# A change to a kernel

A Trainium2 kernel in raw Bass. Each change is traced through the code before it is run; then its result is given, and at the end why.

## The inputs

From the reference program:

~~~python
D_MODEL = 1024
BATCH = 1
SEQ = 512
DEPTH = 1
N_HEADS_A = 8
HEAD_DIM = 64
Q_RANK = 256
KV_RANK = 128
N_IDX_HEADS = 8
IDX_DIM = 64
TOPK_MAX = 256
Q_BLOCK = 128
REL_BUCKETS = 32
REL_MAX_DIST = 128
CONV_CH = 256
CONV_WIDTH = 3
N_MEM = 256
N_MEM_HEADS = 4
MIX_A = N_HEADS_A * HEAD_DIM
MIX_C = N_MEM_HEADS * HEAD_DIM
MIX_WIDTH = MIX_A + CONV_CH + MIX_C
IN_SIZES = (Q_RANK, KV_RANK, IDX_DIM, N_IDX_HEADS, CONV_CH, CONV_CH, CONV_CH, MIX_C)
IN_COLS = Q_RANK + KV_RANK + IDX_DIM + N_IDX_HEADS + 3 * CONV_CH + MIX_C
N_EXPERTS = 64
N_GROUPS = 8
TOPK_GROUPS = 4
TOP_K = 8
D_EXPERT = 256
ROUTED_SCALE = 2.5
MOE_BLOCK = 256
ALPHA = (2.0 * DEPTH) ** 0.25
BETA = (8.0 * DEPTH) ** -0.25
LN_EPS = 1e-5
RMS_EPS = 1e-6
kernel_name = 'hybrid_dsa_shortconv_memxattn_moe_deepnorm'
_drawn_inputs = setup_inputs
def setup_inputs(seed: int = 0) -> dict:
    key = jax.random.key(seed)
    ks = iter(jax.random.split(key, 32))
    L = DEPTH
    def nrm(shape, fan_in, scale=1.0):
        return jax.random.normal(next(ks), shape, jnp.float32) * (scale * fan_in ** -0.5)
    def gain(shape):
        return 1.0 + 0.05 * jax.random.normal(next(ks), shape, jnp.float32)
    def small(shape, s):
        return s * jax.random.normal(next(ks), shape, jnp.float32)
    return {
        'x': jax.random.normal(next(ks), (BATCH, SEQ, D_MODEL), jnp.float32),
        'mem': jax.random.normal(next(ks), (BATCH, N_MEM, D_MODEL), jnp.float32),
        'w_in': nrm((L, D_MODEL, IN_COLS), D_MODEL),
        'q_norm_g': gain((L, Q_RANK)),
        'kv_norm_g': gain((L, KV_RANK)),
        'w_uq': nrm((L, Q_RANK, N_HEADS_A, HEAD_DIM), Q_RANK),
        'w_uk': nrm((L, KV_RANK, N_HEADS_A, HEAD_DIM), KV_RANK),
        'w_uv': nrm((L, KV_RANK, N_HEADS_A, HEAD_DIM), KV_RANK, BETA),
        'w_qidx': nrm((L, Q_RANK, N_IDX_HEADS, IDX_DIM), Q_RANK),
        'rel_bias': small((REL_BUCKETS, N_HEADS_A), 0.5),
        'conv_w': nrm((L, CONV_WIDTH, CONV_CH), CONV_WIDTH),
        'w_mem_k': nrm((L, D_MODEL, MIX_C), D_MODEL),
        'w_mem_v': nrm((L, D_MODEL, MIX_C), D_MODEL, BETA),
        'w_out': nrm((L, MIX_WIDTH, D_MODEL), MIX_WIDTH, BETA),
        'ln1_g': gain((L, D_MODEL)),
        'ln1_b': small((L, D_MODEL), 0.02),
        'w_router': nrm((L, D_MODEL, N_EXPERTS), D_MODEL),
        'router_bias': small((L, N_EXPERTS), 0.01),
        'w_e_gate': nrm((L, N_EXPERTS, D_MODEL, D_EXPERT), D_MODEL),
        'w_e_up': nrm((L, N_EXPERTS, D_MODEL, D_EXPERT), D_MODEL),
        'w_e_down': nrm((L, N_EXPERTS, D_EXPERT, D_MODEL), D_EXPERT, BETA),
        'w_s_gate': nrm((L, D_MODEL, D_EXPERT), D_MODEL),
        'w_s_up': nrm((L, D_MODEL, D_EXPERT), D_MODEL),
        'w_s_down': nrm((L, D_EXPERT, D_MODEL), D_EXPERT, BETA),
        'ln2_g': gain((L, D_MODEL)),
        'ln2_b': small((L, D_MODEL), 0.02),
    }
def setup_inputs(seed=0):
    import zlib
    import numpy as np
    out = dict(_drawn_inputs(seed))
    spreads = {}
    factors = {'kv_norm_g': 3.637, 'ln2_b': 2.812}
    for name, (base, spread) in spreads.items():
        noise = np.random.default_rng([zlib.crc32(name.encode()), seed]).standard_normal(out[name].shape)
        drawn = base * np.exp(spread * noise) if base else spread * noise
        out[name] = jnp.asarray(drawn.astype(out[name].dtype))
    for name, factor in factors.items():
        out[name] = (out[name] * factor).astype(out[name].dtype)
    return out
~~~

## The kernel

This version passes the check below. Parts that the changes do not touch are left out, as marked.

~~~python
import math
from contextlib import ExitStack
import concourse.bass as bass
import numpy as np
from concourse import mybir
F32 = mybir.dt.float32
BF16 = mybir.dt.bfloat16
U32 = mybir.dt.uint32
I32 = mybir.dt.int32
ALU = mybir.AluOpType
ACT = mybir.ActivationFunctionType
AX = mybir.AxisListType
P = 128
T, D = 512, 1024
TB = T // P
DK = D // P
M = 256
MB = M // P
QR, KVR, IDX, NI = 256, 128, 64, 8
H, HD = 8, 64
CC = 256
MH = 4
TOKEN_COLS = QR + KVR + IDX + NI
IN_COLS = TOKEN_COLS + 3 * CC + MH * HD
TOPK = min(256, T // 4)
BUCKETS, MAX_DIST = 32, 128
E, G, TOPG, TOPE = 64, 8, 4, 8
EG = E // G
FE = 256
CAP = 128
ROUNDS = T // CAP
SLOTS = 4
AHEAD = 4
UNROLL = 8
SKEW = 640
ALPHA = 2.0 ** 0.25
LN_EPS, RMS_EPS = 1e-5, 1e-6
NEG = -3.0e38
TAKEN = -3.3e38
MIDWAY = -3.2e38
FAR = float(1 << 20)
HALF = T // 2
COLS = 5
KB = 1024
BASE = 16512
RING = 4
QBS = (3, 2, 1)
FILLS_S = (
# ... lines 49 to 62 left out
FILLS_V = (
# ... lines 64 to 73 left out
NO_S = {f: n for n, f in enumerate(FILLS_S)}
NO_V = {f: n for n, f in enumerate(FILLS_V)}
def bucket_table():
    n = np.arange(T)
    exact = BUCKETS // 2
    far = np.log(np.maximum(n, 1).astype(np.float32) / np.float32(exact)) / np.float32(math.log(MAX_DIST / exact))
    bucket = np.where(n < exact, n, np.minimum(exact + (far * np.float32(BUCKETS - exact)).astype(np.int32), BUCKETS - 1))
    table = np.zeros((BUCKETS, SKEW), np.float32)
    table[bucket, n + P - 1] = 1.0
    return table
def layer_kernel(nc, a, out):
    with ExitStack() as ctx:
        build(nc, ctx, a, out)
def build(nc, ctx, a, out):
    def at(name, kb, *shape, dt=F32):
        return nc.alloc_sbuf_tensor_at(name, [P, *shape], dt, offset=BASE + int(kb * KB))
    def sem(name):
        return ctx.enter_context(nc.semaphore(name))
    def dram(name, *shape):
        return nc.dram_tensor(name, shape, F32, kind="Internal").ap()
    w_in = at("w_in", 0, DK, IN_COLS)
    w_out = at("w_out_sb", 0, DK, D)
    g1 = at("g1", 32, D)
    b1 = at("b1", 36, D)
    w_rt = at("w_rt", 40, DK, E)
    xT = at("xT", 48, DK, T)
    qlT = at("qlT", 48, H, T)
    mem_sb = at("mem_sb", 64, MB, D)
    memT = at("memT", 72, DK, M)
    wmk = at("wmk", 80, DK, MH * HD)
    wmv = at("wmv", 88, DK, MH * HD)
    lm = at("lm", 64, TB, MH, M)
    pmT = at("pmT", 80, MB, MH, T)
    olT = at("olT", 64, H, T)
    X = at("X", 96, TB, D)
    w_uq = at("w_uq_sb", 112, 2, H * HD)
    w_qi = at("w_qi", 116, 2, NI * IDX)
    relu = at("relu", 120, 4, T)
    mixT = at("mixT", 112, DK, T)
    x1T = at("x1T", 128, DK, T)
    B = at("B", 128, H, T)
    sh_acc = at("sh_acc", 112, TB, D)
    qT = at("qT", 144, 4, T)
    qiT = at("qiT", 152, 4, T)
    qmT = at("qmT", 152, 2, T)
    lg = at("lg", 144, 2, 4, T)
    sel = at("sel", 160, 3, T)
    sh_w = at("sh_w", 144, 24 * KB // 4)
    proj = at("proj", 166, TB, QR + KVR)
    kk = at("kk", 172, TB, 2, IDX)
    gcT = at("gcT", 166, 2, T)
    gbT = at("gbT", 170, 2, T)
    u = at("u", 174, 2, T + 2)
    cv = at("cv", 178.125, 2, T)
    pT = at("pT", 168, 4, T)
    latT = at("latT", 182.5, 4, T)
    ckvn = at("ckvn", 190.5, TB, KVR)
    w_uk = at("w_uk_sb", 192.5, H * HD)
    w_uv = at("w_uv_sb", 194.5, H * HD)
    ukT = at("ukT", 196.5, 4, P)
    kmT = at("kmT", 198.5, 2, M)
    vm = at("vm", 200.5, MB, MH * HD)
    onehot = at("onehot", 200.5, SKEW)
    gq = at("gq", 196.5, QR)
    gkv = at("gkv", 197.5, KVR)
    rel = at("rel", 198, H)
    square = at("square", 178.5, QR)
    rv = at("rv", 178.5, SKEW)
    ident = at("ident", 203, P)
    causal = at("causal", 203.5, P)
    small = 204.0
    ss = at("ss", small, 2, TB)
    rms = at("rms", small + .03125, 2, TB)
    iw = at("iw", small + .0625, TB, NI)
    top8 = at("top8", small + .875, 3, 8)
    cw = at("cw", small + .21875, 2, 3)
    mmax = at("mmax", small + .25, TB, MH)
    msum = at("msum", small + .3125, TB, MH)
    amax = at("amax", small + .375, 2 * TB, 4)
    asum = at("asum", small + .5, 2 * TB, 4)
    bn = at("bn", small + .625, TB, 2, 6)
    mv = at("mv", small + .8125, TB, 2)
    rstd = at("rstd", small + .84375, TB)
    zeros = at("zeros", 205, 256)
    W = [at(f"W{s}", 24 * s, 24 * KB // 4) for s in range(SLOTS)]
    xg = [at(f"xg{i}", kb, D) for i, kb in enumerate((128, 132, 160, 164))]
    xgT = [at(f"xgT{i}", 136 + 4 * i, DK, CAP) for i in range(2)]
    y = [at(f"y{i}", 144 + 4 * i, D) for i in range(2)]
    oh = [at(f"oh{i}", 182.5 + i, TB, CAP, dt=BF16) for i in range(AHEAD)]
    h_sb = at("h_sb", 156, FE)
    sg = at("sg", 157, FE)
    hT = at("hT", 158, 2, CAP)
    sh_sg = at("sh_sg", 168, FE)
    sh_h = at("sh_h", 196.5, TB, FE)
    sh_hT = at("sh_hT", 200.5, 2, 2, P)
    sg_r = at("sg_r", 171, TB, E)
    sc = at("sc", 172, TB, E)
    rb = at("rb", 173, E)
    g8 = at("g8", 173.25, TB, G, 8)
    gs = at("gs", 174.25, TB, G)
    gtop = at("gtop", 174.375, TB, 8)
    gidx = at("gidx", 174.5, TB, 8, dt=U32)
    gif = at("gif", 174.625, TB, 8)
    gcmp = at("gcmp", 175, TB, G, TOPG)
    gmask = at("gmask", 175.5, TB, G)
    etop = at("etop", 175.625, TB, 8)
    cand = at("cand", 176, TB, E)
    taken = at("taken", 177, TB, E)
    wts = at("wts", 178, TB, E)
    wsum = at("wsum", 179, TB)
    wrec = at("wrec", 179.03125, TB)
    posm = at("posm", 179.5, TB, E)
    tri = at("tri", 190.5, P, dt=BF16)
    ones = at("ones", 190.75, P, dt=BF16)
    took = at("took", 191, TB, E, dt=BF16)
    iota_c = at("iota_c", 191.5, CAP)
    tok = at("tok", 192, TB)
    giota = at("giota", 192.0625, G)
    cnt = at("cnt", 192.125, 1)
# ... lines 193 to 206 left out
    bank = [ctx.enter_context(nc.psum_tensor(f"bank{i}", [P, 512], F32)) for i in range(8)]
    s_filled, s_emptied = sem("s_filled"), sem("s_emptied")
    v_filled, v_emptied = sem("v_filled"), sem("v_emptied")
    loaded = {n: sem(f"loaded_{n}") for n in (
        "x0", "x1", "x2", "x3", "w_tok", "w_chan", "mem", "wmk", "wmv", "uq", "qi", "uk", "uv", "bucket",
        "rel", "gq", "gkv", "cw", "bias", "w_out", "g1", "b1", "rt", "rb", "sh", "g2", "b2")}
    y_cleared = sem("y_cleared")
    bias_stored, x1_stored = sem("bias_stored"), sem("x1_stored")
    constants = sem("constants")
    squares = sem("squares")
# ... lines 217 to 221 left out
    conv = sem("conv")
# ... lines 223 to 252 left out
    def fill_s(pe, f):
        n = NO_S[f]
        if n >= RING:
            pe.wait_ge(s_emptied, n - RING + 1)
        return bank[n % RING]
    def fill_v(pe, f):
        n = NO_V[f]
        if n >= RING:
            pe.wait_ge(v_emptied, n - RING + 1)
        return bank[RING + n % RING]
    def full_s(act, f):
        act.wait_ge(s_filled, NO_S[f] + 1)
        return bank[NO_S[f] % RING]
    def full_v(dve, f):
        dve.wait_ge(v_filled, NO_V[f] + 1)
        return bank[RING + NO_V[f] % RING]
    def emptied_s(eng, f):
        eng.wait_ge(s_emptied, NO_S[f] + 1)
    def emptied_v(eng, f):
        eng.wait_ge(v_emptied, NO_V[f] + 1)
    def wait_dma(eng, name, n=1):
        eng.wait_ge(loaded[name], 16 * n)
    NORMED = 2 + 1 + 2 * TB
    def scores_until(q, h):
        return QBS.index(q) * (NI + 1) + h + 1
    def chosen_after(r, phase, n):
        return (2 * r + phase) * len(QBS) + n + 1
    CONV = 4
    UNIT = 4 + 1 + 1 + 4
    units = [(q, g) for q in range(TB) for g in range(2)]
    def att_steps(i, n):
        if n <= 5:
            return 5 * (i + 1) + (UNIT - 5) * max(i - 1, 0) - 5 + n
        return 5 * min(i + 2, len(units)) + (UNIT - 5) * i + n - 5
    LN = 2 + 1 + 1 + 1 + 2
    def weights(slot):
        return slot[:, 0:4096].rearrange("p (g k f) -> p g k f", g=2, k=DK), slot[:, 4096:6144].rearrange("p (k n) -> p k n", k=2)
    sh_gu, sh_d = weights(sh_w)
    Wgu, Wd = zip(*[weights(w) for w in W])
    w_rows = lambda ap: ap.rearrange("(p k) n -> p k n", p=P)
    FINAL = 1 + LN
    TAKEN_STEP = 1 + G + 1 + 1 + 1 + 1 + 1 + 1 + 1 + 1 + 1 + 1 + 1 + 1
    ROUTE = TAKEN_STEP + 1 + 3 + 3 + 5
    def slots4(b):
        return b[:, :].rearrange("p (k c) -> p k c", k=4)[:, :, 0:CAP]
    def slot_weight(buf):
        return w_slot[0:CAP, buf:buf + 1]
    def y_free(e, n):
        return (e - (n % 2)) * 8
    def run_experts(eng, step):
        for e in range(AHEAD):
            step(e, e, first=e == 0)
        with eng.Fori(0, (E - 2 * AHEAD) // UNROLL) as i:
            for n in range(AHEAD, AHEAD + UNROLL):
                step(i * UNROLL + n, n)
        for e in range(E - AHEAD, E):
            step(e, e % UNROLL, last=e == E - 1)
    block = ctx.enter_context(nc.Block())
    @block.sync
    def _(sp):
        x_rows = a["x"][0].rearrange("(b p) d -> p b d", p=P)
        win = w_rows(a["w_in"][0])
        for b in range(TB):
            if b == 2:
                sp.dma_start(w_in[:, :, 0:TOKEN_COLS], win[:, :, 0:TOKEN_COLS]).then_inc(loaded["w_tok"], 16)
            sp.dma_start(X[:, b, :], x_rows[:, b, :]).then_inc(loaded[f"x{b}"], 16)
        sp.dma_start(mem_sb[:, :, :], a["mem"][0].rearrange("(b p) d -> p b d", p=P)).then_inc(loaded["mem"], 16)
        sp.dma_start(wmk[:, :, :], w_rows(a["w_mem_k"][0])).then_inc(loaded["wmk"], 16)
        sp.dma_start(wmv[:, :, :], w_rows(a["w_mem_v"][0])).then_inc(loaded["wmv"], 16)
        sp.dma_start(w_in[:, :, TOKEN_COLS:], win[:, :, TOKEN_COLS:]).then_inc(loaded["w_chan"], 16)
        sp.wait_ge(s_filled, NO_S["gb", 1] + 1)
        sp.dma_start(w_out[:, :, :], a["w_out"][0].rearrange("(k p) n -> p k n", p=P)).then_inc(loaded["w_out"], 16)
        for name, dst, src in (("g1", g1, a["ln1_g"]), ("b1", b1, a["ln1_b"])):
            sp.dma_start(dst[:, :], src[0].partition_broadcast(P)).then_inc(loaded[name], 16)
        sp.dma_start(w_rt[:, :, :], w_rows(a["w_router"][0])).then_inc(loaded["rt"], 16)
        sp.wait_ge(s_filled, NO_S["ol", TB - 1, 1] + 1)
        sp.dma_start(sh_gu[:, 0, :, :], w_rows(a["w_s_gate"][0])).then_inc(loaded["sh"], 16)
        sp.dma_start(sh_gu[:, 1, :, :], w_rows(a["w_s_up"][0])).then_inc(loaded["sh"], 16)
        sp.dma_start(sh_d, w_rows(a["w_s_down"][0])).then_inc(loaded["sh"], 16)
        sp.dma_start(rb[:, :], a["router_bias"][0].partition_broadcast(P)).then_inc(loaded["rb"], 16)
        def row(t, e):
            return t[0][bass.ds(e, 1)].rearrange("e r n -> (e r) n")
        def load_e(e, s, done):
            sp.dma_start(Wgu[s][:, 0, :, :], w_rows(row(a["w_e_gate"], e))).then_inc(done, 16)
            sp.dma_start(Wgu[s][:, 1, :, :], w_rows(row(a["w_e_up"], e))).then_inc(done, 16)
            sp.dma_start(Wd[s], w_rows(row(a["w_e_down"], e))).then_inc(done, 16)
        sp.wait_ge(s_filled, NO_S["ya", 3] + 1)
        load_e(0, 2, w_loaded[2])
        load_e(1, 3, w_loaded[3])
        x1_rows = x1_dram.rearrange("(b p) d -> p b d", p=P)
        for b in range(TB):
            sp.wait_ge(ln1, LN * (b + 1))
            sp.dma_start(x1_rows[:, b, :], X[:, b, :]).then_inc(x1_stored, 16)
        sp.wait_ge(s_filled, NO_S["rt", TB - 1] + 1)
        load_e(2, 0, w_loaded[0])
        load_e(3, 1, w_loaded[1])
        sp.wait_ge(v_filled, NO_V["yd", TB - 1, 1] + 1)
        for name, dst, src in (("g2", g2, a["ln2_g"]), ("b2", b2, a["ln2_b"])):
            sp.dma_start(dst[:, :], src[0].partition_broadcast(P)).then_inc(loaded[name], 16)
        with sp.Fori(1, E // SLOTS) as i:
            for n in range(SLOTS):
                sp.wait_ge(down_summed, (i * SLOTS + (n + 1 - SLOTS)) * 2)
                load_e(i * SLOTS + n, (n + 2) % SLOTS, w_loaded[(n + 2) % SLOTS])
        def load_rows(i):
            for b in range(TB):
                sp.dma_start(yr[i][:, b, :], y_dram[i][b * P:(b + 1) * P, :]).then_inc(rows_loaded[i][b], 16)
        sp.wait_ge(scattered[0], 16 * (E // 2))
        load_rows(0)
        sp.wait_ge(scattered[1], 16 * (E // 2))
        sp.wait_ge(over["shift"], 1)
        most = sp.value_load(cnt_i[0:1, 0:1], min_val=0, max_val=T)
        with sp.If(most > CAP):
            with sp.Fori(1, ROUNDS) as r:
                with sp.Fori(0, E) as e:
                    n = (r - 1) * E + e
                    sp.wait_ge(over["oh"], n + 1)
                    load_e(e, 0, over["w"])
            sp.wait_ge(over["sc"], 16 * (ROUNDS - 1) * E)
        load_rows(1)
        out_rows = out[0].rearrange("(b p) d -> p b d", p=P)
        for b in range(TB):
            sp.wait_ge(summed, TB + FINAL * (b + 1))
            sp.dma_start(out_rows[:, b, :], sh_acc[:, b, :]).then_inc(stored, 16)
        sp.wait_ge(stored, 16 * TB)
    @block.gpsimd
    def _(pool):
        pool.memset(ident[:, :], 0.0).then_inc(constants, 1)
        pool.memset(causal[:, :], 0.0).then_inc(constants, 1)
        pool.wait_ge(constants, 2)
        pool.affine_select(out=ident[:, :], in_=ident[:, :], compare_op=ALU.not_equal, fill=1.0,
                           base=0, pattern=[[-1, P]], channel_multiplier=1).then_inc(constants, 1)
        pool.affine_select(out=causal[:, :], in_=causal[:, :], compare_op=ALU.is_ge, fill=NEG,
                           base=0, pattern=[[-1, P]], channel_multiplier=1).then_inc(constants, 1)
        emptied_v(pool, ("bias", 1))
        pool.dma_start(bias_dram, rv[0:H, :]).then_inc(bias_stored, 16)
        pool.wait_ge(bias_stored, 16)
        skewed = bass.AP(bias_dram.tensor, 0, [[1, P], [SKEW, H], [1, T]])
        pool.dma_start(B[:, :, :], skewed).then_inc(loaded["bias"], 16)
        pool.memset(zeros[:, :], 0.0).then_inc(constants, 1)
        pool.wait_ge(constants, 5)
        for i in range(2):
            for b in range(TB):
                pool.dma_start(y_dram[i][b * P:(b + 1) * P, :].rearrange("p (j c) -> p j c", j=4),
                               zeros[:, :].unsqueeze(1).to_broadcast([P, 4, 256])).then_inc(y_cleared, 16)
        pool.wait_ge(s_filled, NO_S["ol", TB - 1, 1] + 1)
        pool.memset(ones[:, :], 1.0).then_inc(tables, 1)
        pool.memset(tri[:, :], 1.0).then_inc(tables, 1)
        pool.wait_ge(tables, 2)
        pool.affine_select(out=tri[:, :], in_=tri[:, :], compare_op=ALU.is_gt, fill=0.0,
                           base=0, pattern=[[1, P]], channel_multiplier=-1).then_inc(tables, 1)
        pool.iota(iota_c[:, :], [[1, CAP]], base=0, channel_multiplier=0, allow_small_or_imprecise_dtypes=True).then_inc(tables, 1)
        pool.iota(tok[:, :], [[P, TB]], base=0, channel_multiplier=1, allow_small_or_imprecise_dtypes=True).then_inc(tables, 1)
        pool.iota(giota[:, :], [[1, G]], base=0, channel_multiplier=0, allow_small_or_imprecise_dtypes=True).then_inc(tables, 1)
        pool.wait_ge(v_filled, NO_V["gu", TB - 1] + 1)
        for i in range(2):
            pool.memset(xg[i][:, :], 0.0).then_inc(xg_clear, 1)
        pool.wait_ge(xg_clear, 2)
        pool.wait_ge(x1_stored, 16 * TB)
        last_token = pool.to_reg(T - 1)
        def gather(buf, ibuf, done):
            pool.sem_inc(pool_turns, 1)
            pool.indirect_dma_start(out=xg[buf][0:CAP, :], out_offset=None, in_=x1_dram[:, :],
                                    in_offset=bass.IndirectOffsetOnAxis(ap=idx_u[0:CAP, ibuf:ibuf + 1], axis=0),
                                    bounds_check=last_token, oob_is_err=False).then_inc(done, 16)
        def scatter(buf, ibuf, done):
            pool.sem_inc(pool_turns, 1)
            pool.indirect_dma_start(out=y_dram[buf][:, :], out_offset=bass.IndirectOffsetOnAxis(ap=idx_u[0:CAP, ibuf:ibuf + 1], axis=0),
                                    in_=y[buf][0:CAP, :], in_offset=None, bounds_check=last_token, oob_is_err=False,
                                    compute_op=ALU.add).then_inc(done, 16)
        def gather_e(e, n):
            if isinstance(e, int) and e < AHEAD:
                emptied_v(pool, ("slots",))
            else:
                pool.wait_ge(idx_made, (e - AHEAD + 1) * 2)
                pool.wait_ge(xgT_summed, e * 2 - 6)
            gather(n % 4, n % UNROLL, gathered[n % 4])
        def scatter_e(e, n, first=False):
            pool.wait_ge(y_s, e + 1)
            pool.wait_ge(y_v, e + 1)
            if not first:
                pool.wait_ge(scattered[n % 2], y_free(e, n))
            scatter(n % 2, n % UNROLL, scattered[n % 2])
        pool.wait_ge(y_cleared, 2 * TB * 16)
        for e in range(AHEAD):
            if e == 2:
                pool.wait_ge(v_filled, NO_V["yd", TB - 1, 1] + 1)
                for i in (2, 3):
                    pool.memset(xg[i][:, :], 0.0).then_inc(xg_clear, 1)
                pool.wait_ge(xg_clear, 4)
            gather_e(e, e)
        for e in range(AHEAD):
            gather_e(e + AHEAD, e + AHEAD)
            scatter_e(e, e, first=e < 2)
        with pool.Fori(0, (E - 2 * AHEAD) // UNROLL) as i:
            for n in range(AHEAD, AHEAD + UNROLL):
                gather_e(i * UNROLL + (n + AHEAD), n + AHEAD)
                scatter_e(i * UNROLL + n, n)
        for e in range(E - AHEAD, E):
            scatter_e(e, e)
        for i in range(2):
            pool.wait_ge(scattered[i], 16 * (E // 2))
        pool.wait_ge(over["shift"], 1)
        most = pool.value_load(cnt_i[0:1, 0:1], min_val=0, max_val=T)
        with pool.If(most > CAP):
            with pool.Fori(0, (ROUNDS - 1) * E) as n:
                pool.wait_ge(over["idx"], n * 2 + 2)
                gather(0, 0, over["gat"])
                pool.wait_ge(over["ys"], n + 1)
                pool.wait_ge(over["yv"], n + 1)
                scatter(1, 0, over["sc"])
                pool.wait_ge(over["sc"], n * 16 + 16)
    @block.scalar
    def _(act):
        def load(dst, src, name):
            act.dma_start(dst, src).then_inc(loaded[name], 16)
        load(onehot[0:BUCKETS, :], a["buckets"], "bucket")
        load(rel[0:BUCKETS, :], a["rel_bias"], "rel")
        load(w_uk[:, :], a["w_uk"][0].rearrange("c h d -> c (h d)"), "uk")
        load(gq[:, :], a["q_norm_g"][0].partition_broadcast(P), "gq")
        load(gkv[:, :], a["kv_norm_g"][0].partition_broadcast(P), "gkv")
        load(w_qi[:, :, :], a["w_qidx"][0].rearrange("(k p) h d -> p k (h d)", p=P), "qi")
        load(w_uq[:, :, :], a["w_uq"][0].rearrange("(k p) h d -> p k (h d)", p=P), "uq")
        load(w_uv[:, :], a["w_uv"][0].rearrange("c h d -> c (h d)"), "uv")
        for c in range(2):
            for j in range(3):
                load(cw[:, c, j:j + 1], a["conv_w"][0][j:j + 1, c * P:(c + 1) * P].rearrange("o p -> p o"), "cw")
        def empty(f, dst, scale=1.0, view=None):
            b = full_s(act, f)
            act.activation(dst, view(b) if view else b[:, :], ACT.Copy, scale=scale).then_inc(s_emptied, 1)
        four = lambda b: b[:, :].rearrange("p (k t) -> p k t", k=4)
        def x_half(b):
            empty(("xT", b, 0), xT[:, 0:4, b * P:(b + 1) * P], view=four)
        def mem_half(b):
            empty(("memT", b, 0), memT[:, 0:4, b * P:(b + 1) * P], view=four)
        def sum_squares(b):
            emptied_v(act, ("proj", b))
            for k, (lo, n) in enumerate(((0, QR), (QR, KVR))):
                if b or k:
                    act.wait_ge(squares, 2 * b + k)
                else:
                    emptied_v(act, ("proj", 0))
                    act.wait_ge(bias_stored, 16)
                act.activation(square[:, 0:n], proj[:, b, lo:lo + n], ACT.Square,
                               accum_out=ss[:, k, b:b + 1]).then_inc(squares, 1)
        x_half(0)
        x_half(1)
        x_half(2)
        sum_squares(0)
        x_half(3)
        sum_squares(1)
        mem_half(0)
        sum_squares(2)
        mem_half(1)
        sum_squares(3)
        act.wait_ge(normed, 2)
        act.activation(rms[:, :, :], rms[:, :, :], ACT.Sqrt).then_inc(squares, 1)
        for m in range(2):
            empty(("kmT", m), kmT[:, m, :], view=lambda b: b[:, 0:M])
        act.wait_ge(normed, NORMED)
        empty(("ukT",), ukT[:, :, :], view=four)
        for b in range(TB):
            empty(("cT", b), latT[:, :, b * P:(b + 1) * P], view=four)
        for m in range(4):
            empty(("qiT", m), qiT[:, m, :])
        for n, (q, h) in enumerate((q, h) for q in QBS for h in range(NI)):
            w = (q + 1) * P
            b = full_s(act, ("dot", q, h))
            if n >= 4:
                q0, h0 = QBS[(n - 4) // NI], (n - 4) % NI
                act.wait_ge(scored, scores_until(q0, h0))
            act.activation(relu[:, n % 4, 0:w], b[:, 0:w], ACT.Relu).then_inc(s_emptied, 1)
        for b in range(MB):
            empty(("vm", b), vm[:, b, :], view=lambda b: b[:, 0:MH * HD])
        for m in range(4):
            empty(("qT", m), qT[:, m, :])
        for m in range(2):
            empty(("qm", m), qmT[:, m, :], scale=HD ** -0.5)
        for b in range(TB):
            for j in range(2):
                empty(("ml", b, j), lm[:, b, 2 * j:2 * j + 2, :], view=lambda b: b[:, :].rearrange("p (i m) -> p i m", i=2))
        def mem_exps(b):
            act.wait_ge(mem_soft, 2 * (b + 1))
            for i in range(MH):
                act.activation(lm[:, b, i, :], lm[:, b, i, :], ACT.Exp, bias=mmax[:, b, i:i + 1],
                               accum_out=msum[:, b, i:i + 1]).then_inc(mem_exp, 1)
        for c in range(2):
            empty(("gc", c), gcT[:, c, :])
            empty(("gb", c), gbT[:, c, :])
            if c == 0:
                for b in range(TB):
                    mem_exps(b)
        for h in range(H):
            empty(("ql", h), qlT[:, h, :], scale=HD ** -0.5)
        def mem_outputs():
            for b in range(TB):
                for m in range(MB):
                    empty(("pmT", b, m), pmT[:, m, :, b * P:(b + 1) * P], view=four)
            act.wait_ge(scored, scores_until(QBS[-1], NI - 1))
            for j in range(2):
                empty(("yc", j), mixT[:, 6 + j, :])
        def att_exps(i):
            q, g = units[i]
            w = (q + 1) * P
            act.wait_ge(soft, att_steps(i, 5))
            for h in range(4):
                act.activation(lg[:, i % 2, h, 0:w], lg[:, i % 2, h, 0:w], ACT.Exp, bias=amax[:, i, h:h + 1],
                               accum_out=asum[:, i, h:h + 1]).then_inc(att_exp, 1)
# ... lines 560 to 573 left out
        def ln_root(b):
            act.wait_ge(ln1, LN * b + 4)
            act.activation(rstd[:, b:b + 1], rstd[:, b:b + 1], ACT.Sqrt).then_inc(root1, 1)
        def scores_of(b):
            empty(("x1T", b, 0), x1T[:, 0:4, b * P:(b + 1) * P], view=four)
            bk = full_s(act, ("rt", b))
            act.activation(sg_r[:, b, :], bk[:, 0:E], ACT.Sigmoid).then_inc(s_emptied, 1)
        def shared_silu(b):
            act.wait_ge(v_filled, NO_V["gu", b] + 1)
            if b:
                emptied_v(act, ("gu", b - 1))
            act.activation(sh_sg[:, :], bank[RING + NO_V["gu", b] % RING][:, 0:FE], ACT.Silu).then_inc(sh_silu, 1)
        def shared_hT(b):
            bk = full_s(act, ("shT", b))
            if b >= 2:
                act.wait_ge(v_filled, NO_V["yd", b - 2, 1] + 1)
            act.activation(sh_hT[:, b % 2, :, :], bk[:, 0:2 * P].rearrange("p (k t) -> p k t", k=2), ACT.Copy).then_inc(s_emptied, 1)
# ... lines 591 to 603 left out
        def finish_y(e, n, first=False):
            act.wait_ge(down_summed, e * 2 + 1)
            if not first:
                act.wait_ge(scattered[n % 2], y_free(e, n))
            act.activation(y[n % 2][0:CAP, 0:512], bank[5][0:CAP, :], ACT.Copy, scale=slot_weight(n % UNROLL)).then_inc(y_s, 1)
        def transpose_x(e, n):
            act.wait_ge(xgT_summed, e * 2 + 1)
            act.activation(xgT[n % 2][:, 0:4, :], slots4(bank[2]), ACT.Copy).then_inc(xgT_s, 1)
        def expert(e, n, first=False, last=False):
            act.wait_ge(gu_summed, e + 1)
            if not first:
                act.wait_ge(h_made, e)
            act.activation(sg[0:CAP, :], bank[0][0:CAP, 0:FE], ACT.Silu).then_inc(silu_made, 1)
            if not last:
                transpose_x(e + 1, n + 1)
            if not first:
                finish_y(e - 1, n - 1, first=isinstance(e, int) and e - 1 < 2)
            act.wait_ge(hT_summed, e + 1)
            act.activation(hT[:, :, :], slots4(bank[4])[:, 0:2, :], ACT.Copy).then_inc(hT_made, 1)
# ... lines 623 to 641 left out
    def _(dve):
        def empty(f, dst, view=None):
            b = full_v(dve, f)
            dve.tensor_copy(dst, view(b) if view else b[:, :]).then_inc(v_emptied, 1)
# ... lines 646 to 661 left out
        def x_half(b):
            empty(("xT", b, 1), xT[:, 4:8, b * P:(b + 1) * P], view=four)
        def mem_half(b):
            empty(("memT", b, 1), memT[:, 4:8, b * P:(b + 1) * P], view=four)
        def projected(b):
            bk = full_v(dve, ("proj", b))
            dve.tensor_copy(proj[:, b, :], bk[:, 0:QR + KVR])
            dve.tensor_copy(kk[:, b, :, :], bk[:, QR + KVR:QR + KVR + IDX].unsqueeze(1).to_broadcast([P, 2, IDX]))
            dve.tensor_scalar(iw[:, b, :], bk[:, QR + KVR + IDX:TOKEN_COLS], NI ** -0.5 * IDX ** -0.5, None,
                              ALU.mult).then_inc(v_emptied, 1)
        x_half(0)
# ... lines 673 to 681 left out
        dve.wait_ge(squares, 2 * TB)
        for k, n in enumerate((QR, KVR)):
            dve.tensor_scalar(rms[:, k, :], ss[:, k, :], 1.0 / n, RMS_EPS, ALU.mult, ALU.add).then_inc(normed, 1)
        dve.wait_ge(squares, 2 * TB + 1)
# ... lines 686 to 689 left out
        for b in range(TB):
            dve.scalar_tensor_tensor(proj[:, b, 0:QR], proj[:, b, 0:QR], rms[:, 0, b:b + 1], gq[:, :],
                                     ALU.mult, ALU.mult).then_inc(normed, 1)
            dve.scalar_tensor_tensor(ckvn[:, b, :], proj[:, b, QR:QR + KVR], rms[:, 1, b:b + 1], gkv[:, :],
                                     ALU.mult, ALU.mult).then_inc(normed, 1)
        for q in QBS:
# ... lines 696 to 698 left out
                emptied_s(dve, ("dot", q, h))
                r = relu[:, NO_S["dot", q, h] - NO_S["dot", QBS[0], 0] & 3, 0:w]
                if h == 0:
                    dve.tensor_scalar(sq, r, iw[:, q, 0:1], None, ALU.mult).then_inc(scored, 1)
                else:
                    dve.wait_ge(scored, scores_until(q, h - 1))
                    dve.scalar_tensor_tensor(sq, r, iw[:, q, h:h + 1], sq, ALU.mult, ALU.add).then_inc(scored, 1)
            dve.wait_ge(scored, scores_until(q, NI - 1))
            dve.wait_ge(constants, 4)
            dve.tensor_tensor(sel[:, q - 1, q * P:w], sel[:, q - 1, q * P:w], causal[:, :], ALU.add).then_inc(scored, 1)
        dve.wait_ge(scored, len(QBS) * (NI + 1))
        for r in range(TOPK // 8):
            for n, q in enumerate(QBS):
                if r:
                    dve.wait_ge(chosen, chosen_after(r - 1, 1, n))
                dve.max(top8[:, n, :], sel[:, q - 1, 0:(q + 1) * P]).then_inc(chosen, 1)
            for n, q in enumerate(QBS):
                sq = sel[:, q - 1, 0:(q + 1) * P]
                dve.wait_ge(chosen, chosen_after(r, 0, n))
                dve.match_replace(sq, top8[:, n, :], sq, TAKEN).then_inc(chosen, 1)
        for n, q in enumerate(QBS):
            sq = sel[:, q - 1, 0:(q + 1) * P]
            dve.wait_ge(chosen, chosen_after(TOPK // 8 - 1, 1, n))
            dve.tensor_scalar(sq, sq, MIDWAY, NEG, ALU.is_ge, ALU.mult).then_inc(chosen, 1)
        def mem_max(b):
            emptied_s(dve, ("ml", b, 1))
            dve.reduce_max(mmax[:, b, :], lm[:, b, :, :], AX.X).then_inc(mem_soft, 1)
            dve.wait_ge(mem_soft, 2 * b + 1)
            dve.tensor_scalar(mmax[:, b, :], mmax[:, b, :], -1.0, None, ALU.mult).then_inc(mem_soft, 1)
        def mem_norm(b):
            dve.wait_ge(mem_exp, MH * (b + 1))
            dve.reciprocal(msum[:, b, :], msum[:, b, :]).then_inc(mem_soft, 1)
            dve.wait_ge(mem_soft, 2 * TB + 2 * b + 1)
            dve.tensor_tensor(lm[:, b, :, :], lm[:, b, :, :], msum[:, b, :].unsqueeze(2).to_broadcast([P, MH, M]),
                              ALU.mult).then_inc(mem_soft, 1)
        def convolution(c):
            dve.memset(u[:, c, 0:2], 0.0)
            emptied_s(dve, ("gc", c))
            bk = full_v(dve, ("hc", c))
            dve.tensor_tensor(u[:, c, 2:], gcT[:, c, :], bk[:, :], ALU.mult).then_inc(v_emptied, 1)
            emptied_v(dve, ("hc", c))
            dve.tensor_scalar(cv[:, c, :], u[:, c, 0:T], cw[:, c, 0:1], None, ALU.mult).then_inc(conv, 1)
            for j in (1, 2):
                dve.wait_ge(conv, CONV * c + j)
                dve.scalar_tensor_tensor(cv[:, c, :], u[:, c, j:j + T], cw[:, c, j:j + 1], cv[:, c, :],
                                         ALU.mult, ALU.add).then_inc(conv, 1)
            dve.wait_ge(conv, CONV * c + 3)
            emptied_s(dve, ("gb", c))
            dve.tensor_tensor(mixT[:, 4 + c, :], cv[:, c, :], gbT[:, c, :], ALU.mult).then_inc(conv, 1)
        for b in range(TB):
            mem_max(b)
        wait_dma(dve, "cw", 6)
        convolution(0)
        for b in range(TB):
            mem_norm(b)
        convolution(1)
        wait_dma(dve, "bias")
        def bias_of(h, w):
            return B[:, h, w - 1::-1]
        def att_max(i):
            q, g = units[i]
            w = (q + 1) * P
            mask = causal[:, :] if q == 0 else sel[:, q - 1, 0:w]
            if i >= 2:
                dve.wait_ge(s_filled, NO_S[("pT", *units[i - 2], units[i - 2][0])] + 1)
            for h in range(4):
                bk = full_v(dve, ("lg", q, g, h))
                dve.tensor_tensor(lg[:, i % 2, h, 0:w], bias_of(4 * g + h, w), bk[:, 0:w], ALU.add).then_inc(v_emptied, 1)
            for h in range(4):
                emptied_v(dve, ("lg", q, g, h))
                dve.tensor_tensor_reduce(out=lg[:, i % 2, h, 0:w], in0=lg[:, i % 2, h, 0:w], in1=mask, scale=1.0,
                                         scalar=-3.4e38, op0=ALU.add, op1=ALU.max,
                                         accum_out=amax[:, i, h:h + 1]).then_inc(soft, 1)
            dve.wait_ge(soft, att_steps(i, 4))
            dve.tensor_scalar(amax[:, i, :], amax[:, i, :], -1.0, None, ALU.mult).then_inc(soft, 1)
        def att_norm(i):
            q, g = units[i]
            w = (q + 1) * P
            dve.wait_ge(att_exp, 4 * (i + 1))
            dve.reciprocal(asum[:, i, :], asum[:, i, :]).then_inc(soft, 1)
            dve.wait_ge(soft, att_steps(i, 6))
            for h in range(4):
                dve.tensor_scalar(lg[:, i % 2, h, 0:w], lg[:, i % 2, h, 0:w], asum[:, i, h:h + 1], None,
                                  ALU.mult).then_inc(soft, 1)
        att_max(0)
        for i in range(len(units)):
            if i + 1 < len(units):
                att_max(i + 1)
            att_norm(i)
        wait_dma(dve, "g1")
        wait_dma(dve, "b1")
        def residual(b, j):
            bk = full_v(dve, ("mo", b, j))
            xs = X[:, b, j * 512:(j + 1) * 512]
            dve.scalar_tensor_tensor(xs, xs, ALPHA, bk[:, :], ALU.mult, ALU.add).then_inc(v_emptied, 1)
        def first_norm(b):
            emptied_v(dve, ("mo", b, 1))
            layer_norm(X[:, b, :], X[:, b, :], bn[:, b, :, :], mv[:, b, :], rstd[:, b:b + 1], g1[:, :], b1[:, :],
                       ln1, LN * b, root1, b + 1)
        def x1_half(b):
            empty(("x1T", b, 1), x1T[:, 4:8, b * P:(b + 1) * P], view=four)
        steps = [0]
        def step(ins):
            ins.then_inc(routed, 1)
            steps[0] += 1
        def after():
            dve.wait_ge(routed, steps[0])
# ... lines 806 to 856 left out
        def shared_mul(b):
            bk = full_v(dve, ("gu", b))
            dve.wait_ge(sh_silu, b + 1)
            dve.tensor_tensor(sh_h[:, b, :], sh_sg[:, :], bk[:, FE:2 * FE], ALU.mult).then_inc(v_emptied, 1)
        def shared_add(b):
            for j in range(2):
                bk = full_v(dve, ("yd", b, j))
                dve.scalar_tensor_tensor(sh_acc[:, b, j * 512:(j + 1) * 512], X[:, b, j * 512:(j + 1) * 512], ALPHA, bk[:, :],
                                         ALU.mult, ALU.add).then_inc(v_emptied, 1)
        def slots_of(e, dst, done):
            dve.tensor_tensor(dst[:, :, :], iota_c[:, :].unsqueeze(1).to_broadcast([P, TB, CAP]),
                              posm[:, :, bass.ds(e, 1)].to_broadcast([P, TB, CAP]), ALU.is_equal).then_inc(done, 1)
        def weight_of(row, buf):
            return dve.reduce_sum(slot_weight(buf), row[:, 2:COLS], AX.X)
        def index_of(row, buf):
            return dve.tensor_scalar(idx_u[0:CAP, buf:buf + 1], row[:, 1:2], row[:, 0:1], FAR + HALF, ALU.add, ALU.add)
# ... lines 873 to 913 left out
        def indices(buf, done):
            weight_of(bank[1][0:CAP, 0:COLS], buf).then_inc(done, 1)
            index_of(bank[1][0:CAP, 0:COLS], buf).then_inc(done, 1)
        def finish_y(e, n, first=False):
            dve.wait_ge(down_summed, e * 2 + 2)
            if not first:
                dve.wait_ge(scattered[n % 2], y_free(e, n))
            dve.tensor_scalar(y[n % 2][0:CAP, 512:1024], bank[6][0:CAP, :], slot_weight(n % UNROLL), None, ALU.mult).then_inc(y_v, 1)
        def transpose_x(e, n):
            dve.wait_ge(xgT_summed, e * 2 + 2)
            dve.tensor_copy(xgT[n % 2][:, 4:8, :], slots4(bank[3])).then_inc(xgT_v, 1)
        def make_slots(e, n):
            if not isinstance(e, int) or e >= 2 * AHEAD:
                dve.wait_ge(idx_summed, e - (2 * AHEAD - 1))
            slots_of(e, oh[n % AHEAD], oh_made)
        def make_indices(e, n):
            dve.wait_ge(idx_summed, e - (AHEAD - 1))
            indices(n % UNROLL, idx_made)
# ... lines 932 to 980 left out
    def _(pe):
        def mm(dst, lhsT, rhs, start, stop):
            return pe.matmul(dst, lhsT, rhs, start=start, stop=stop)
        def transposes(dst, srcs):
            for i, s in enumerate(srcs):
                last = pe.transpose(dst[:, i * P:i * P + s.shape[0]], s, ident[0:s.shape[0], 0:s.shape[0]])
            return last
        def summed(dst, pairs):
            for i, (l, r) in enumerate(pairs):
                last = mm(dst, l, r, i == 0, i == len(pairs) - 1)
            return last
# ... lines 992 to 997 left out
        def turned(name, b, src):
            cols = src.rearrange("p (c k) -> p k c", k=DK)
            transposes(fill_s(pe, (name, b, 0)), [cols[:, k, :] for k in range(4)]).then_inc(s_filled, 1)
            transposes(fill_v(pe, (name, b, 1)), [cols[:, k, :] for k in range(4, 8)]).then_inc(v_filled, 1)
        def x_turned(b):
            wait_dma(pe, f"x{b}")
            turned("xT", b, X[:, b, :])
        def project(b):
            emptied_s(pe, ("xT", b, 0))
            emptied_v(pe, ("xT", b, 1))
            summed(fill_v(pe, ("proj", b))[:, 0:TOKEN_COLS],
                   [(xT[:, k, b * P:(b + 1) * P], w_in[:, k, 0:TOKEN_COLS]) for k in range(DK)]).then_inc(v_filled, 1)
        x_turned(0)
        x_turned(1)
        wait_dma(pe, "w_tok")
        project(0)
        x_turned(2)
        project(1)
        x_turned(3)
        project(2)
        wait_dma(pe, "mem")
        turned("memT", 0, mem_sb[:, 0, :])
        project(3)
        turned("memT", 1, mem_sb[:, 1, :])
        emptied_s(pe, ("memT", MB - 1, 0))
        emptied_v(pe, ("memT", MB - 1, 1))
        wait_dma(pe, "wmk")
        for m in range(2):
            summed(fill_s(pe, ("kmT", m))[:, 0:M],
                   [(wmk[:, k, m * P:(m + 1) * P], memT[:, k, :]) for k in range(DK)]).then_inc(s_filled, 1)
        wait_dma(pe, "uk")
        transposes(fill_s(pe, ("ukT",)), [w_uk[:, m * P:(m + 1) * P] for m in range(4)]).then_inc(s_filled, 1)
        pe.wait_ge(normed, NORMED)
        for b in range(TB):
            transposes(fill_s(pe, ("cT", b)), [proj[:, b, 0:P], proj[:, b, P:2 * P], ckvn[:, b, :],
                                               kk[:, b, :, :].rearrange("p i d -> p (i d)")]).then_inc(s_filled, 1)
        emptied_s(pe, ("cT", TB - 1))
        wait_dma(pe, "qi")
        for m in range(4):
            summed(fill_s(pe, ("qiT", m))[:, :], [(w_qi[:, k, m * P:(m + 1) * P], latT[:, k, :]) for k in range(2)]).then_inc(s_filled, 1)
        for q in QBS:
            w = (q + 1) * P
            for h in range(NI):
                emptied_s(pe, ("qiT", h // 2))
                lo = h % 2 * IDX
                b = fill_s(pe, ("dot", q, h))
                mm(b[:, 0:w], qiT[lo:lo + IDX, h // 2, q * P:(q + 1) * P], latT[lo:lo + IDX, 3, 0:w], True, True).then_inc(s_filled, 1)
        def channels(dst, lo):
            return summed(dst[:, :], [(w_in[:, k, lo:lo + P], xT[:, k, :]) for k in range(DK)])
        wait_dma(pe, "wmv")
        for b in range(MB):
            summed(fill_s(pe, ("vm", b))[:, 0:MH * HD],
                   [(memT[:, k, b * P:(b + 1) * P], wmv[:, k, :]) for k in range(DK)]).then_inc(s_filled, 1)
        wait_dma(pe, "uq")
        for m in range(4):
            summed(fill_s(pe, ("qT", m))[:, :], [(w_uq[:, k, m * P:(m + 1) * P], latT[:, k, :]) for k in range(2)]).then_inc(s_filled, 1)
        wait_dma(pe, "w_chan")
        for m in range(2):
            channels(fill_s(pe, ("qm", m)), TOKEN_COLS + 3 * CC + m * P).then_inc(s_filled, 1)
        emptied_s(pe, ("qm", 1))
        emptied_s(pe, ("vm", MB - 1))
        for b in range(TB):
            for j in range(2):
                bk = fill_s(pe, ("ml", b, j))
                for i in range(2):
                    last = mm(bk[:, i * M:(i + 1) * M], qmT[j * HD:(j + 1) * HD, i, b * P:(b + 1) * P], kmT[j * HD:(j + 1) * HD, i, :], True, True)
                last.then_inc(s_filled, 1)
        for c in range(2):
            channels(fill_s(pe, ("gc", c)), TOKEN_COLS + CC + c * P).then_inc(s_filled, 1)
            channels(fill_v(pe, ("hc", c)), TOKEN_COLS + 2 * CC + c * P).then_inc(v_filled, 1)
            channels(fill_s(pe, ("gb", c)), TOKEN_COLS + c * P).then_inc(s_filled, 1)
        emptied_s(pe, ("qT", 3))
        for h in range(H):
            lo = h % 2 * HD
            mm(fill_s(pe, ("ql", h))[:, :], ukT[lo:lo + HD, h // 2, :], qT[lo:lo + HD, h // 2, :], True, True).then_inc(s_filled, 1)
        emptied_s(pe, ("ql", H - 1))
        def logits(i):
            q, g = units[i]
            w = (q + 1) * P
            for h in range(4):
                mm(fill_v(pe, ("lg", q, g, h))[:, 0:w], qlT[:, 4 * g + h, q * P:(q + 1) * P], latT[:, 2, 0:w], True, True).then_inc(v_filled, 1)
        logits(0)
        for b in range(TB):
            pe.wait_ge(mem_soft, 2 * TB + 2 * (b + 1))
            for m in range(MB):
                transposes(fill_s(pe, ("pmT", b, m)), [lm[:, b, s, m * P:(m + 1) * P] for s in range(MH)]).then_inc(s_filled, 1)
        emptied_s(pe, ("pmT", TB - 1, MB - 1))
        for i in range(2):
            bk = fill_s(pe, ("yc", i))
            for j in range(2):
                h = 2 * i + j
                for m in range(MB):
                    last = mm(bk[j * HD:(j + 1) * HD, :], vm[:, m, h * HD:(h + 1) * HD], pmT[:, m, 2 * j + i, :], m == 0, m == MB - 1)
            last.then_inc(s_filled, 1)
        logits(1)
        for i, (q, g) in enumerate(units):
            if i + 2 < len(units):
                logits(i + 2)
            pe.wait_ge(soft, att_steps(i, UNIT))
            for s in range(q + 1):
                transposes(fill_s(pe, ("pT", q, g, s)), [lg[:, i % 2, h, s * P:(s + 1) * P] for h in range(4)]).then_inc(s_filled, 1)
            bk = fill_s(pe, ("ol", q, g))
            for s in range(q + 1):
                emptied_s(pe, ("pT", q, g, s))
                last = mm(bk[:, :], ckvn[:, s, :], pT[:, s, :], s == 0, s == q)
            last.then_inc(s_filled, 1)
        emptied_s(pe, ("ol", TB - 1, 1))
        for m in range(4):
            bk = fill_s(pe, ("ya", m))
# ... lines 1107 to 1113 left out
        def output(b, j):
            summed(fill_v(pe, ("mo", b, j))[:, :],
                   [(mixT[:, k, b * P:(b + 1) * P], w_out[:, k, j * 512:(j + 1) * 512]) for k in range(DK)]).then_inc(v_filled, 1)
        def x1_transposed(b):
            pe.wait_ge(ln1, LN * (b + 1))
            turned("x1T", b, X[:, b, :])
        def router_logits(b):
            emptied_s(pe, ("x1T", b, 0))
            emptied_v(pe, ("x1T", b, 1))
            summed(fill_s(pe, ("rt", b))[:, 0:E], [(x1T[:, k, b * P:(b + 1) * P], w_rt[:, k, :]) for k in range(DK)]).then_inc(s_filled, 1)
        def gate_up(dst, xt, w):
            return summed(dst, [(xt[:, k, :], w[:, :, k, :]) for k in range(DK)])
        def shared_up(b):
            gate_up(fill_v(pe, ("gu", b))[:, :], x1T[:, :, b * P:(b + 1) * P], sh_gu).then_inc(v_filled, 1)
        def shared_turned(b):
            emptied_v(pe, ("gu", b))
            hh = sh_h[:, b, :].rearrange("p (c k) -> p k c", k=2)
            transposes(fill_s(pe, ("shT", b)), [hh[:, k, :] for k in range(2)]).then_inc(s_filled, 1)
        def shared_down(b):
            emptied_s(pe, ("shT", b))
            for j in range(2):
                summed(fill_v(pe, ("yd", b, j))[:, :], [(sh_hT[:, b % 2, k, :], sh_d[:, k, j * 512:(j + 1) * 512]) for k in range(2)]).then_inc(v_filled, 1)
        def slot_table(dst, e, buf):
            return summed(dst, [(oh[buf][:, b, :], tab[:, b, bass.ds(e, 1), :].rearrange("p e c -> p (e c)")) for b in range(TB)])
# ... lines 1138 to 1173 left out
        def tokens(buf, done):
            cols = xg[buf][0:CAP, :].rearrange("p (c k) -> p k c", k=DK)
            transposes(bank[2], [cols[:, k, :] for k in range(4)]).then_inc(done, 1)
            transposes(bank[3], [cols[:, k, :] for k in range(4, 8)]).then_inc(done, 1)
        h_cols = h_sb[0:CAP, :].rearrange("p (c k) -> p k c", k=2)
        def down(s, done):
            for j in range(2):
                summed(bank[5 + j][0:CAP, :], [(hT[:, k, :], Wd[s][:, k, j * 512:(j + 1) * 512]) for k in range(2)]).then_inc(done, 1)
        def tokens_e(e, n):
            pe.wait_ge(gathered[n % 4], (e - n % 4) * 4 + 16)
            if not (isinstance(e, int) and e == 0):
                pe.wait_ge(xgT_s, e)
                pe.wait_ge(xgT_v, e)
            tokens(n % 4, xgT_summed)
        def down_e(e, n, first=False):
            pe.wait_ge(hT_made, e + 1)
            if not first:
                pe.wait_ge(y_s, e)
                pe.wait_ge(y_v, e)
            down((n + 2) % SLOTS, down_summed)
        def table_e(e, n, first=False):
            pe.wait_ge(oh_made, e + 1)
            if not first:
                pe.wait_ge(idx_made, (e - AHEAD) * 2)
            slot_table(bank[1][0:CAP, 0:COLS], e, n % AHEAD).then_inc(idx_summed, 1)
# ... lines 1199 to 1238 left out
NAMES = ("x", "mem", "w_in", "q_norm_g", "kv_norm_g", "w_uq", "w_uk", "w_uv", "w_qidx", "rel_bias", "conv_w",
         "w_mem_k", "w_mem_v", "w_out", "ln1_g", "ln1_b", "w_router", "router_bias", "w_e_gate", "w_e_up",
         "w_e_down", "w_s_gate", "w_s_up", "w_s_down", "ln2_g", "ln2_b")
def kernel(**inputs):
    import concourse.bacc as bacc
    from concourse.bass_utils import run_bass_kernel_spmd
    nc = bacc.Bacc("TRN2", target_bir_lowering=False, num_devices=1)
    given = {n: np.ascontiguousarray(inputs[n]) for n in NAMES}
    given["buckets"] = bucket_table()
    arrays = {f"in_{n}": v for n, v in given.items()}
    aps = {n: nc.dram_tensor(f"in_{n}", v.shape, mybir.dt.from_np(v.dtype), kind="ExternalInput").ap() for n, v in given.items()}
    out = nc.dram_tensor("out_0", (1, T, D), F32, kind="ExternalOutput").ap()
    layer_kernel(nc, aps, out)
    r = run_bass_kernel_spmd(nc, [arrays], core_ids=[0])
    return r.results[0]["out_0"]
~~~

## The check

Each version is built for the chip and then run in the instruction-level simulator with its race detector on. The run must end, and the outputs must be finite and agree with the reference within bounds. A version can fail by a data race, a semaphore race, a deadlock, NaN or inf, wrong values, a read of memory that it has not written, or a refusal by the build. The simulator fills memory that was never written with NaN and refuses most reads of bytes that still belong to an earlier tile. The race detector takes semaphore waits and drains, with what follows from them, as order. Queue order serves between TensorE's matmuls and transposes, except in the row-tile case below; on another engine it does not order a compute instruction's write after an earlier compute instruction's read, whatever the distance. It also counts as data races, when nothing orders them, two engines on one PSUM bank and 32-partition quadrant, reads included; two matmuls from different row tiles of one tiling mode into one bank and quadrant; and two Pool instructions in which different Q7 cores both read or both write the same 16 partitions, the cores being counted from each operand's start partition. A wait on an engine's compute instruction covers its earlier compute instructions. Most reads of SBUF or PSUM bytes last written under another tensor's name are refused, padding included.

## Change 1, to the kernel above

~~~diff
--- before.py
+++ after.py
@@ -137,7 +137,7 @@
     gq = at("gq", 196.5, QR)
     gkv = at("gkv", 197.5, KVR)
     rel = at("rel", 198, H)
-    square = at("square", 178.5, QR)
+    square = at("square", 181, QR)
     rv = at("rv", 178.5, SKEW)
     ident = at("ident", 203, P)
     causal = at("causal", 203.5, P)
@@ -319,7 +319,8 @@
         sp.dma_start(mem_sb[:, :, :], a["mem"][0].rearrange("(b p) d -> p b d", p=P)).then_inc(loaded["mem"], 16)
         sp.dma_start(wmk[:, :, :], w_rows(a["w_mem_k"][0])).then_inc(loaded["wmk"], 16)
         sp.dma_start(wmv[:, :, :], w_rows(a["w_mem_v"][0])).then_inc(loaded["wmv"], 16)
-        sp.dma_start(w_in[:, :, TOKEN_COLS:], win[:, :, TOKEN_COLS:]).then_inc(loaded["w_chan"], 16)
+        for k in range(0, DK, 2):
+            sp.dma_start(w_in[:, k:k + 2, TOKEN_COLS:], win[:, k:k + 2, TOKEN_COLS:]).then_inc(loaded["w_chan"], 16)
         sp.wait_ge(s_filled, NO_S["gb", 1] + 1)
         sp.dma_start(w_out[:, :, :], a["w_out"][0].rearrange("(k p) n -> p k n", p=P)).then_inc(loaded["w_out"], 16)
         for name, dst, src in (("g1", g1, a["ln1_g"]), ("b1", b1, a["ln1_b"])):
@@ -390,6 +391,7 @@
         pool.dma_start(B[:, :, :], skewed).then_inc(loaded["bias"], 16)
         pool.memset(zeros[:, :], 0.0).then_inc(constants, 1)
         pool.wait_ge(constants, 5)
+        wait_dma(pool, "w_chan", DK // 2)
         for i in range(2):
             for b in range(TB):
                 pool.dma_start(y_dram[i][b * P:(b + 1) * P, :].rearrange("p (j c) -> p j c", j=4),
@@ -491,7 +493,6 @@
                     act.wait_ge(squares, 2 * b + k)
                 else:
                     emptied_v(act, ("proj", 0))
-                    act.wait_ge(bias_stored, 16)
                 act.activation(square[:, 0:n], proj[:, b, lo:lo + n], ACT.Square,
                                accum_out=ss[:, k, b:b + 1]).then_inc(squares, 1)
         x_half(0)
@@ -748,6 +749,7 @@
         for b in range(TB):
             mem_max(b)
         wait_dma(dve, "cw", 6)
+        dve.wait_ge(bias_stored, 16)
         convolution(0)
         for b in range(TB):
             mem_norm(b)
@@ -1051,7 +1053,7 @@
         wait_dma(pe, "uq")
         for m in range(4):
             summed(fill_s(pe, ("qT", m))[:, :], [(w_uq[:, k, m * P:(m + 1) * P], latT[:, k, :]) for k in range(2)]).then_inc(s_filled, 1)
-        wait_dma(pe, "w_chan")
+        wait_dma(pe, "w_chan", DK // 2)
         for m in range(2):
             channels(fill_s(pe, ("qm", m)), TOKEN_COLS + 3 * CC + m * P).then_inc(s_filled, 1)
         emptied_s(pe, ("qm", 1))
~~~

### Trace

1. The diff, in order.
   - `square` moves from 178.5 to 181.
   - SP splits the `w_chan` load into four DMAs over `k = 0, 2, 4, 6`, all on `loaded["w_chan"]`.
   - Pool gains `wait_dma(pool, "w_chan", DK // 2)` before the `y_dram` clears.
   - Act loses `act.wait_ge(bias_stored, 16)` before the first square.
   - DVE gains `dve.wait_ge(bias_stored, 16)` before `convolution(0)`.
   - PE's wait on `w_chan` becomes `DK // 2`, which is 64.

2. Bytes of `square`. `QR` fp32 values are 1 KiB, so it spans 181 to 182. `rv` holds 640 fp32, 2560 bytes, from 178.5 to exactly 181.0, so the two touch without overlapping. `kk` ends at 174, `u` holds 4112 bytes and ends near 178.016, and `latT` begins at 182.5. `cv` spans 178.125 to 182.125, and its `c=1` half begins at 180.125. Of the printed early tensors only `cv` shares these bytes.

3. Is the first square now free to start without the bias DMA? Act formerly waited because `square` lay on `rv`, which `pool.dma_start(bias_dram, rv[0:H, :])` reads. The new bytes are disjoint from `rv`. Its input `proj[:, 0]` is still guarded by `emptied_v(act, ("proj", 0))`. Later squares wait on `squares` at `2 * b + k`: 1 for b=0,k=1; 4 for b=2,k=0; 7 for b=3,k=1. Each write to `square` therefore follows the previous one's completion. That closes Act's own write order.

4. The removed wait also carried an indirect order: the `rv` read finished, then Act's squares, then DVE past `dve.wait_ge(squares, 2 * TB)`, then the `cv` writes. Is `cv` over `rv` now unordered? `cv[:, 0, :]` spans 178.125 to 180.125, well inside `rv`, and its first write is in `convolution(0)`. Directly ahead of that call stands `dve.wait_ge(bias_stored, 16)`. The one DMA on that semaphore adds 16, and the Trainium skill on DMA says only the full 16 means every engine's share has landed, so the read of `rv` is over. `convolution(1)` follows on the same queue with the wait already behind it. No unordered pair remains.

5. Does any other writer of 178.5 to 181 slip in before that DVE wait? `u` stops at 178.016 and `pT` at 176. The router buffers `wts`, `wsum` and `posm` belong to the stage after attention, beyond the convolution on DVE. `rv` itself is written before `emptied_v(pool, ("bias", 1))`. None is early.

6. `cv[:, 1, :]` lies over `square`. Act's last square raises `squares` to 8, and DVE waits for 8 before `rms`, far ahead of the convolution. `square` is never read; `cv` is written in full by the `tensor_scalar` on `u[:, c, 0:T]` before the next op reads it, under its own name. Ordered, and no foreign-name read.

7. Could DVE's new wait hang? Pool issues the `rv` DMA after `constants` 2 and `emptied_v(pool, ("bias", 1))`. In the earlier version Act needed `bias_stored` before `sum_squares(0)`, and DVE needed those squares before normalising, so the bias banks must be emptied before that point on DVE. That emptying (in lines left out) is already behind DVE at `convolution(0)`. Pool's own wait on `w_chan` stands after the `rv` and `B` DMAs, so it cannot delay `bias_stored`. No cycle.

8. The split load. For k=0 the destination is `w_in[:, 0:2, 456:1480]`, for k=4 rows 4:6, and for k=6 rows 6:8; the source `win` is sliced alike. All eight rows are covered once, with 128 partitions and 1024-column runs. The four increments sum to 64. PE waits 16 × 4 = 64, so no partial sum satisfies it; the skill's warning about DMAs sharing a semaphore concerns intermediate thresholds, and none is printed.

9. Does reuse of `w_in` still follow the load? `w_out` is loaded after `s_filled` reaches `("gb", 1)`, whose PE matmuls follow the 64 wait. All four writes and the reads precede it. The bytes end at 46.25 KiB, short of `xT` at 48.

10. Pool's wait for 64: SP issues the four DMAs with no wait of its own ahead of them. Pool's later clears of `y_dram` read `zeros`, guarded by `constants` 5, and nothing in SP's path up to `w_chan` needs Pool. `wait_dma` is an outer function taking any engine. It only delays the clears.

11. Weighing: no fault emerged. The riskiest new access is `cv[:, 0, :]` over `rv` while the bias DMA may be reading it, closed by the moved `dve.wait_ge(bias_stored, 16)`. The unprinted allocations leave a small doubt. The expected outcome is that the version passes.

Verdict before the run: it passes the check (chance of passing: 93 in 100).

### Result

The version passed the check.

## Why change 1 passed

A near version failed with a data race:

~~~text
RaceCondition: Single-core race (core 0)
WRITE(cv_82) without proper synchronization with prior op READ(rv_96) that updates bias_stored to 16, but this WRITE only waited on bias_stored >= 0. The prior op is SDMA packets on SWDGE queue 0 (qPoolDynamic) engines 0,1,2,3,4,5,6,7 (#0 on engine 0).
Prior Instruction I-357 :  PL DMACopy wait:S[v_emptied]>=2 out=[dt.float32@bias_rows_set:[[640, 8], [1, 640]]] in=[dt.float32@rv_96_set:[[640, 8], [1, 640]]] queue=qPoolDynamic mode=Copy oob_is_err=True cce_op=AluOpType.bypass single_packet=False ant_dge_precooked=False  update:S[bias_stored]+=16
[cut]
~~~

From that version to this one:

~~~diff
--- before.py
+++ after.py
@@ -750,4 +750,5 @@
             mem_max(b)
         wait_dma(dve, "cw", 6)
+        dve.wait_ge(bias_stored, 16)
         convolution(0)
         for b in range(TB):
~~~

`square` now starts at 181, exactly where `rv` ends (178.5 + 2.5 KiB), so `act.wait_ge(bias_stored, 16)` could leave Act. That wait had a second use. `cv` spans 178.125 to 182.125, and `cv[:, 0, :]` (178.125 to 180.125) overlaps the `rv` bytes that `pool.dma_start(bias_dram, rv[0:H, :])` reads. Formerly DVE was ordered after that read through Act's squares and `dve.wait_ge(squares, 2 * TB)`. With Act's wait gone, the squares carry no such order, and `wait_dma(dve, "bias")` comes only after `convolution(1)`.

`dve.wait_ge(bias_stored, 16)` before `convolution(0)` supplies the order directly. The near version lacks just this line, and its message names the pair: WRITE(cv_82) against READ(rv_96) by I-357, which raises `bias_stored` to 16, with the write having waited only for 0. The check's rule is that waits and drains, with what follows from them, are order. The Trainium skill on DMA adds that only the full 16 means the whole transfer is done. `cv[:, 1, :]` follows on DVE behind the same wait.

The split load is complete at 4 × 16 = 64, which PE and Pool both await. The passing simulator run settles nothing about a chip, which was not run.

The trace in hindsight. Step 4 decided it: it followed the removed Act wait to its second use, protecting `rv` from `cv`, and closed that with the new DVE wait; the near message confirms the very pair. One detail of step 4 is false, though not its conclusion: `cv[:, 0, :]` does not lie "well inside `rv`", since it starts at 178.125, before `rv` at 178.5, and the two share 178.5 to 180.125. Step 7 rested partly on left-out lines for when the bias banks are emptied, inferring it from the earlier version's waits; the message's `wait:S[v_emptied]>=2` on I-357 agrees with an early emptying, and the passing run settles that the wait does not hang. Steps 2 and 5 could not see the left-out allocations; the pass shows no conflict there that the checker reports.

To carry over. When a scratch buffer is moved and the wait that guarded its old bytes is removed, list every other tensor on those bytes and check whether its first write was ordered only through that wait.
